# Start-up of the first FFN: conditioning, first norm and first weight chunks reordered by hand, small loads moved to another queue

A Trainium2 kernel in Tile, reviewed for correctness before it was run.

## The reference

~~~python
import jax, jax.numpy as jnp
from jax import lax
import numpy as np
D_MODEL = 2048
BATCH = 1
SEQ = 256
DEPTH = 1
RET_HEADS = 8
RET_QK_DIM = 128
RET_V_DIM = 256
RET_CHUNK = 128
RET_ROPE_BASE = 10000.0
SWA_Q_HEADS = 32
SWA_KV_HEADS = 8
SWA_HEAD_DIM = 64
SWA_WINDOW = 128
SWA_BLOCK = 128
D_FF = 5632
NORM_EPS = 1e-6
NEG_INF = -1e30
RET_QK_W = RET_HEADS * RET_QK_DIM
RET_V_W = RET_HEADS * RET_V_DIM
SWA_Q_W = SWA_Q_HEADS * SWA_HEAD_DIM
SWA_KV_W = SWA_KV_HEADS * SWA_HEAD_DIM
IN_SIZES = [RET_QK_W, RET_QK_W, RET_V_W, RET_V_W, SWA_Q_W, SWA_KV_W, SWA_KV_W, D_MODEL, D_MODEL]
IN_WIDTH = sum(IN_SIZES)
IN_SPLITS = [int(v) for v in np.cumsum(IN_SIZES)[:-1]]
N_MOD = 9
kernel_name = 'hybrid_retention_swa_macaron_adaln'
def rms_norm(x, gain):
    xf = x.astype(jnp.float32)
    y = xf * lax.rsqrt(jnp.mean(xf * xf, axis=-1, keepdims=True) + NORM_EPS)
    return (y * gain.astype(jnp.float32)).astype(x.dtype)
def modulate(h, shift, scale):
    return h * (1.0 + scale[:, None, :]) + shift[:, None, :]
def swiglu(h, w_gu, w_down):
    gate, up = jnp.split(h @ w_gu, 2, axis=-1)
    return (jax.nn.silu(gate) * up) @ w_down
def rotary(t, pos):
    half = t.shape[-1] // 2
    inv_freq = 1.0 / (RET_ROPE_BASE ** (jnp.arange(half, dtype=jnp.float32) / half))
    ang = pos[:, None] * inv_freq[None, :]
    cos = jnp.cos(ang)[None, :, None, :]
    sin = jnp.sin(ang)[None, :, None, :]
    t1, t2 = t[..., :half], t[..., half:]
    return jnp.concatenate([t1 * cos - t2 * sin, t2 * cos + t1 * sin], axis=-1)
def retention_chunkwise(q, k, v):
    b, s, h, dk = q.shape
    dv = v.shape[-1]
    C = RET_CHUNK
    n = s // C
    log_gamma = jnp.log(1.0 - 2.0 ** (-5.0 - jnp.arange(h, dtype=jnp.float32)))
    idx = jnp.arange(C, dtype=jnp.float32)
    diff = idx[:, None] - idx[None, :]
    intra_decay = jnp.where(diff[None] >= 0,
                            jnp.exp(log_gamma[:, None, None] * jnp.maximum(diff, 0.0)[None]), 0.0)
    k = k * (dk ** -0.5)
    qc = q.reshape(b, n, C, h, dk)
    kc = k.reshape(b, n, C, h, dk)
    vc = v.reshape(b, n, C, h, dv)
    scores = jnp.einsum('bnqhd,bnkhd->bnhqk', qc, kc) * intra_decay[None, None]
    intra = jnp.einsum('bnhqk,bnkhe->bnqhe', scores, vc)
    k_decay = jnp.exp(log_gamma[None, :] * (C - 1.0 - idx[:, None]))
    chunk_kv = jnp.einsum('bnkhd,kh,bnkhe->nbhde', kc, k_decay, vc)
    chunk_decay = jnp.exp(log_gamma * C)[None, :, None, None]
    def step(state, kv):
        return chunk_decay * state + kv, state
    _, prev = lax.scan(step, jnp.zeros((b, h, dk, dv), jnp.float32), chunk_kv)
    q_decay = jnp.exp(log_gamma[None, :] * (idx[:, None] + 1.0))
    cross = jnp.einsum('bnqhd,nbhde->bnqhe', qc, prev) * q_decay[None, None, :, :, None]
    return (intra + cross).reshape(b, s, h, dv)
def swa_with_sinks(q, k, v, sinks):
    b, s, hq, d = q.shape
    hkv = k.shape[2]
    g = hq // hkv
    L = SWA_BLOCK
    n = s // L
    qb = q.reshape(b, n, L, hkv, g, d)
    def band(t):
        tp = jnp.pad(t, ((0, 0), (L, 0), (0, 0), (0, 0)))
        prev = tp[:, :s].reshape(b, n, L, hkv, d)
        cur = t.reshape(b, n, L, hkv, d)
        return jnp.concatenate([prev, cur], axis=2)
    kb, vb = band(k), band(v)
    logits = jnp.einsum('bnqhgd,bnkhd->bnhgqk', qb, kb).astype(jnp.float32) * (d ** -0.5)
    iq = jnp.arange(L)[:, None]
    ik = jnp.arange(2 * L)[None, :]
    rel = iq + L - ik
    blk = jnp.arange(n)[:, None, None]
    valid = (rel >= 0)[None] & (rel < SWA_WINDOW)[None] & (blk * L - L + ik[None] >= 0)
    logits = jnp.where(valid[None, :, None, None], logits, NEG_INF)
    sink = jnp.broadcast_to(sinks.reshape(hkv, g).astype(jnp.float32)[None, None, :, :, None, None],
                            logits.shape[:-1] + (1,))
    probs = jax.nn.softmax(jnp.concatenate([logits, sink], axis=-1), axis=-1)[..., :-1]
    out = jnp.einsum('bnhgqk,bnkhd->bnqhgd', probs.astype(v.dtype), vb)
    return out.reshape(b, s, hq * d)
def token_mixing(h, w_in, w_ret_branch, w_swa_branch, w_out, sinks):
    b, s, _ = h.shape
    rq, rk, rv, rg, sq, sk, sv, gl_ret, gl_swa = jnp.split(h @ w_in, IN_SPLITS, axis=-1)
    pos = jnp.arange(s, dtype=jnp.float32)
    rq = rotary(rq.reshape(b, s, RET_HEADS, RET_QK_DIM).astype(jnp.float32), pos)
    rk = rotary(rk.reshape(b, s, RET_HEADS, RET_QK_DIM).astype(jnp.float32), pos)
    rv = rv.reshape(b, s, RET_HEADS, RET_V_DIM).astype(jnp.float32)
    ro = retention_chunkwise(rq, rk, rv)
    ro = ro * lax.rsqrt(jnp.mean(ro * ro, axis=-1, keepdims=True) + NORM_EPS)
    ro = (jax.nn.silu(rg.astype(jnp.float32)) * ro.reshape(b, s, RET_V_W)).astype(h.dtype)
    y_ret = ro @ w_ret_branch
    so = swa_with_sinks(sq.reshape(b, s, SWA_Q_HEADS, SWA_HEAD_DIM),
                        sk.reshape(b, s, SWA_KV_HEADS, SWA_HEAD_DIM),
                        sv.reshape(b, s, SWA_KV_HEADS, SWA_HEAD_DIM), sinks)
    y_swa = so @ w_swa_branch
    merged = jax.nn.sigmoid(gl_ret) * y_ret + jax.nn.sigmoid(gl_swa) * y_swa
    return merged @ w_out
def setup_inputs(seed: int = 0) -> dict:
    key = jax.random.key(seed)
    ks = jax.random.split(key, 18)
    f32 = jnp.float32
    D = D_MODEL
    def nrm(k, shape, scale):
        return jax.random.normal(k, shape, f32) * scale
    return {
        'x': nrm(ks[0], (BATCH, SEQ, D), 1.0),
        'c': nrm(ks[1], (BATCH, D), 1.0),
        'w_ada': nrm(ks[2], (DEPTH, D, N_MOD * D), 0.5 * D ** -0.5),
        'b_ada': nrm(ks[3], (DEPTH, N_MOD * D), 0.01),
        'norm_ffn1': 1.0 + nrm(ks[4], (DEPTH, D), 0.02),
        'w_ffn1_gu': nrm(ks[5], (DEPTH, D, 2 * D_FF), D ** -0.5),
        'w_ffn1_down': nrm(ks[6], (DEPTH, D_FF, D), D_FF ** -0.5),
        'norm_mix': 1.0 + nrm(ks[7], (DEPTH, D), 0.02),
        'w_in': nrm(ks[8], (DEPTH, D, IN_WIDTH), D ** -0.5),
        'w_ret_branch': nrm(ks[9], (DEPTH, RET_V_W, D), RET_V_W ** -0.5),
        'w_swa_branch': nrm(ks[10], (DEPTH, SWA_Q_W, D), SWA_Q_W ** -0.5),
        'w_out': nrm(ks[11], (DEPTH, D, D), D ** -0.5),
        'sinks': nrm(ks[12], (DEPTH, SWA_Q_HEADS), 1.0),
        'norm_ffn2': 1.0 + nrm(ks[13], (DEPTH, D), 0.02),
        'w_ffn2_gu': nrm(ks[14], (DEPTH, D, 2 * D_FF), D ** -0.5),
        'w_ffn2_down': nrm(ks[15], (DEPTH, D_FF, D), D_FF ** -0.5),
        'norm_final': 1.0 + nrm(ks[16], (D,), 0.02),
    }
def reference(x, c, w_ada, b_ada, norm_ffn1, w_ffn1_gu, w_ffn1_down, norm_mix, w_in,
              w_ret_branch, w_swa_branch, w_out, sinks, norm_ffn2, w_ffn2_gu, w_ffn2_down,
              norm_final):
    b = x.shape[0]
    c_act = jax.nn.silu(c)
    for l in range(DEPTH):
        mod = (c_act @ w_ada[l] + b_ada[l]).reshape(b, N_MOD, D_MODEL)
        h = modulate(rms_norm(x, norm_ffn1[l]), mod[:, 0], mod[:, 1])
        x = x + 0.5 * mod[:, 2][:, None, :] * swiglu(h, w_ffn1_gu[l], w_ffn1_down[l])
        h = modulate(rms_norm(x, norm_mix[l]), mod[:, 3], mod[:, 4])
        x = x + mod[:, 5][:, None, :] * token_mixing(h, w_in[l], w_ret_branch[l], w_swa_branch[l],
                                                      w_out[l], sinks[l])
        h = modulate(rms_norm(x, norm_ffn2[l]), mod[:, 6], mod[:, 7])
        x = x + 0.5 * mod[:, 8][:, None, :] * swiglu(h, w_ffn2_gu[l], w_ffn2_down[l])
    return rms_norm(x, norm_final)
_drawn_inputs = setup_inputs
def setup_inputs(seed=0):
    import zlib
    import numpy as np
    out = dict(_drawn_inputs(seed))
    spreads = {}
    factors = {'b_ada': 6.85,
     'norm_ffn1': 8.0,
     'norm_mix': 8.0,
     'sinks': 64.0,
     'norm_ffn2': 21.86,
     'norm_final': 8.57}
    for name, (base, spread) in spreads.items():
        noise = np.random.default_rng([zlib.crc32(name.encode()), seed]).standard_normal(out[name].shape)
        drawn = base * np.exp(spread * noise) if base else spread * noise
        out[name] = __import__('jax').numpy.asarray(drawn.astype(out[name].dtype))
    for name, factor in factors.items():
        out[name] = (out[name] * factor).astype(out[name].dtype)
    return out
~~~

## The kernel before

This version passed the check below.

Parts that the change does not touch are left out, as marked.

~~~python
from contextlib import ExitStack
import numpy as np
import concourse.bass as bass
import concourse.tile as tile
from concourse import mybir
from concourse._compat import with_exitstack
F32 = mybir.dt.float32
F32R = mybir.dt.float32r
U16 = mybir.dt.uint16
AF = mybir.ActivationFunctionType
ALU = mybir.AluOpType
AX = mybir.AxisListType
PSUM = bass.MemoryType.PSUM
P = 128
S = 256
D = 2048
DFF = 5632
NT = S // P
KD = D // P
KF = DFF // P
CH = 512
KB = 4
EPS = 1e-6
RAWS = 4
EARLY = 6
RH, RDK, RDV = 8, 128, 256
QH, KVH, HD = 32, 8, 64
O_RQ, O_RK, O_RV, O_RG = 0, 1024, 2048, 4096
O_SQ, O_SK, O_SV, O_GR, O_GS = 6144, 8192, 8704, 9216, 11264
C_ID = 0
C_COS = C_ID + P
C_SIN = C_COS + NT * 64
C_MASK = C_SIN + NT * 64
C_DEC = C_MASK + 3 * P
C_END = C_DEC + RH * 2 * P
def constants():
# ... lines 37 to 52 left out
    return np.ascontiguousarray(
        np.concatenate(
# ... lines 55 to 62 left out
            ],
            axis=1,
        ).astype(f)
    )
@with_exitstack
def layer_kernel(
# ... lines 69 to 81 left out
    w_out,
    sinks,
    norm_ffn2,
    w_ffn2_gu,
    w_ffn2_down,
    norm_final,
    consts,
    out,
):
    nc = tc.nc
    ctx.enter_context(tc.manual_schedule(engines={mybir.EngineType.SP}))
    b_ada = b_ada[0]
    one = ctx.enter_context(tc.tile_pool(name="one", bufs=1))
    raws = ctx.enter_context(tc.tile_pool(name="raws", bufs=RAWS))
    wsp = ctx.enter_context(tc.tile_pool(name="wsp", bufs=3))
    asp = ctx.enter_context(tc.tile_pool(name="asp", bufs=2))
    slots = ctx.enter_context(tc.tile_pool(name="slots", bufs=4))
    tmp = ctx.enter_context(tc.tile_pool(name="tmp", bufs=5))
    two = ctx.enter_context(tc.tile_pool(name="two", bufs=2))
    psa = ctx.enter_context(tc.tile_pool(name="psa", bufs=4, space=PSUM))
    psm = ctx.enter_context(tc.tile_pool(name="psm", bufs=2, space=PSUM))
    psd = ctx.enter_context(tc.tile_pool(name="psd", bufs=2, space=PSUM))
# ... lines 104 to 107 left out
    def acc_bank():
        return psa.tile([P, CH], F32, tag="acc", name=nm("pa"))
    def bank():
        return psm.tile([P, CH], F32, tag="ps", name=nm("ps"))
    def side_bank():
        return psd.tile([P, CH], F32, tag="pd", name=nm("pd"))
    def t512():
        return tmp.tile([P, CH], F32, tag="t512", name=nm("t"))
    def a512():
        return t512()
    def slot():
        return slots.tile([P, KD * S], F32, tag="slot", name=nm("slot"))
    def small(n, tag):
        return two.tile([P, n], F32, tag=tag, name=nm(tag))
    small_c = one.tile([P, C_DEC], F32, tag="small_c", name="small_c")
    ident = small_c[:, C_ID : C_ID + P]
    c_row = one.tile([P, D], F32, tag="row", name="c_row")[0:1, :]
    nc.sync.dma_start(c_row, c)
    b_rows = b_ada.rearrange("(k p) -> k p", p=P)
    rows = t512()
    def small_loads():
        nc.sync.dma_start(ident, consts[:, C_ID : C_ID + P])
        for i, src in enumerate((norm_ffn1, norm_mix, norm_ffn2)):
            nc.sync.dma_start(
                rows[i * KD : (i + 1) * KD, :P], src[0].rearrange("(k p) -> k p", p=P)
            )
        nc.sync.dma_start(rows[:, P : 2 * P], b_rows[:P])
        nc.sync.dma_start(rows[: 9 * KD - P, 2 * P : 3 * P], b_rows[P:])
    x_sb = one.tile([P, NT, D], F32, tag="x", name="x_sb")
    eps = one.tile([P, 1], F32, tag="eps", name="eps")
    nc.vector.memset(eps, EPS)
    ones = t512()[0:1, :P]
    nc.vector.memset(ones, 1.0)
    sink_b = one.tile([P, QH], F32, tag="sink", name="sink_b")
    cact = one.tile([P, D], F32, tag="cact", name="cact")
    for j in range(D // CH):
        pt = acc_bank()
        nc.tensor.matmul(pt, ones, c_row[:, j * CH : (j + 1) * CH], start=True, stop=True)
        nc.scalar.activation(cact[:, j * CH : (j + 1) * CH], pt, AF.Silu)
    gains = one.tile([P, 3, KD], F32, tag="gains", name="gains")
    bcols = one.tile([P, 9, KD], F32, tag="bcols", name="bcols")
    def columns_in():
        pt = bank()
        nc.tensor.transpose(pt[:, : 3 * KD], rows[: 3 * KD, :P], ident[: 3 * KD, : 3 * KD])
        nc.tensor.transpose(pt[:, P : 2 * P], rows[:, P : 2 * P], ident)
        nc.tensor.transpose(
            pt[:, 2 * P : P + 9 * KD],
            rows[: 9 * KD - P, 2 * P : 3 * P],
            ident[: 9 * KD - P, : 9 * KD - P],
        )
        nc.vector.tensor_copy(gains.rearrange("p g k -> p (g k)"), pt[:, : 3 * KD])
        nc.vector.tensor_copy(bcols.rearrange("p m k -> p (m k)"), pt[:, P : P + 9 * KD])
        for m in (1, 4, 7):
            nc.vector.tensor_scalar_add(bcols[:, m, :], bcols[:, m, :], 1.0)
    modc = one.tile([P, 9, KD], F32, tag="modc", name="modc")
    AQ = 4
    def ada_load(m, k, w, loads=1):
        src = w_ada[(m * KD + k) * P : (m * KD + k + 1) * P, :]
        for i in range(loads):
            at = slice(i * D // loads, (i + 1) * D // loads)
            nc.sync.dma_start(w[:, at], src[:, at])
    def ada_pass(k, w, sums, q, passes=AQ):
        at = slice(q * D // passes, (q + 1) * D // passes)
        nc.vector.tensor_tensor_reduce(
            out=w[:, at],
            in0=w[:, at],
            in1=cact[:, at],
            scale=1.0,
            scalar=0.0,
            op0=ALU.mult,
            op1=ALU.add,
            accum_out=sums[:, k, q : q + 1],
        )
    def ada_sums():
        return two.tile([P, KD, AQ], F32, tag="sums", name=nm("sums"))
    def ada_end(m, ks, sums, i=None, passes=AQ):
        dest = modc[:, m, ks]
        nc.vector.tensor_reduce(out=dest, in_=sums[:, ks, :passes], axis=AX.X, op=ALU.add)
        nc.vector.tensor_add(dest, dest, bcols[:, m, ks])
        if i is not None:
            nc.vector.tensor_mul(dest, dest, gains[:, i, ks])
    def raw_row():
        raw = raws.tile([P, KB, CH], F32, tag="raw", name=nm("raw"))
        return raw.rearrange("p k n -> p (k n)")
    def two_rows():
        both = slot()
        turn = [both[:, :D], both[:, D:]]
        def place():
            turn.append(turn.pop(0))
            return turn[-1]
        return place
    def conditioning(outputs, place, ahead, behind):
        tiles = [(m, k) for m, _, _ in outputs for k in range(KD)]
        held = {}
        step = 0
        for m, gain, row in outputs:
            sums = ada_sums()
            for k in range(KD):
                for q in range(AQ):
                    for i in range(step // AQ, min((step + ahead) // AQ + 1, len(tiles))):
                        if i not in held:
                            held[i] = place()
                            ada_load(*tiles[i], held[i])
                    if behind is not None and step < 2 * AQ:
                        with tc.issue_after(behind.ins):
                            ada_pass(k, held[step // AQ], sums, q)
                    else:
                        ada_pass(k, held[step // AQ], sums, q)
                    step += 1
                    if k == KD - 1 and q == AQ - 1:
                        ada_end(m, slice(0, KD), sums, gain)
                        if row is not None:
                            gate_out(m, row)
                    yield
    def gate_out(m, row):
        ps = bank()
        nc.tensor.transpose(ps[:KD, :P], modc[:, m, :], ident)
        flat = t512()[:KD, :P]
        nc.scalar.mul(flat, ps[:KD, :P], row)
        nc.gpsimd.dma_start(gate_d[m // 3].rearrange("(k p) -> k p", p=P), flat)
    def gate_row():
        return one.tile([P, D], F32, tag="row", name=nm("row"))
    gate_d = [tc.dram_tile([D], F32, name=f"gate_d{i}") for i in range(3)]
    def gate_load(row, m):
        nc.gpsimd.dma_start(row, gate_d[m // 3][None, :].broadcast_to([P, D]))
    pace = {"steps": iter(()), "rate": 0.0, "due": 0.0, "behind": None}
    def set_pace(outputs, halves, place, ahead):
        assert next(pace["steps"], None) is None
        pace["steps"] = conditioning(outputs, place, ahead, pace["behind"])
        pace["rate"] = len(outputs) * KD * AQ / halves
        pace["due"] = 0.0
    def tick():
        pace["due"] += pace["rate"]
        while pace["due"] >= 1.0:
            pace["due"] -= 1.0
            next(pace["steps"], None)
    side = []
    def step():
        while side:
            try:
                next(side[0])
                break
            except StopIteration:
                side.pop(0)
    def load(w, kb, c0):
        raw = raws.tile([P, KB, CH], F32, tag="raw", name=nm("raw"))
        nc.sync.dma_start(
            raw,
            w[kb * KB * P : (kb + 1) * KB * P, c0 : c0 + CH].rearrange(
                "(k p) n -> p k n", p=P
            ),
        )
        return raw
    def products(banks, ah, al, wh, wl, starts, ends, halves=range(NT)):
        n = ah.shape[1]
        for j in range(n):
            first, last = starts and j == 0, ends and j == n - 1
            for t in halves:
                ts = slice(t * P, (t + 1) * P)
                ps = banks[t]
                nc.tensor.matmul(ps, ah[:, j, ts], wh[:, j, :], start=first, stop=False)
                nc.tensor.matmul(ps, al[:, j, ts], wh[:, j, :], start=False, stop=False)
                nc.tensor.matmul(ps, ah[:, j, ts], wl[:, j, :], start=False, stop=last)
    def split(pool, tag, src, n, hi_engine="act"):
        k = src.shape[1]
        hi = pool.tile([P, 2, n], F32R, tag=tag + "h", name=nm(tag + "h"))[:, :k, :]
        lo = pool.tile([P, 2, n], F32R, tag=tag + "l", name=nm(tag + "l"))[:, :k, :]
        nc.scalar.copy(hi, src)
        nc.vector.tensor_sub(lo, src, hi.bitcast(F32))
        return hi, lo
    def pair_tile():
        return asp.tile([P, 2, CH], F32, tag="a", name=nm("a"))
    class Held:
        def __init__(self):
            self.hi = one.tile([P, KD, S], F32R, tag="hh", name=nm("hh"))
            self.lo = one.tile([P, KD, S], F32R, tag="hl", name=nm("hl"))
        def pair(self, k2):
            return self.hi[:, 2 * k2 : 2 * k2 + 2, :], self.lo[:, 2 * k2 : 2 * k2 + 2, :]
    class Whole:
        def __init__(self, tiles):
            self.tiles = tiles
        def pair(self, k2, home=None):
            t = self.tiles[k2 * 2 // KD]
            j = (2 * k2) % KD
            v = t.rearrange("p (k s) -> p k s", s=S)[:, j : j + 2, :]
            if home is None:
                home = pair_tile()
            hi, lo = (
                home[:, i].rearrange("p (k s) -> p k s", k=2).bitcast(F32R) for i in range(2)
            )
            nc.scalar.copy(hi, v)
            nc.vector.tensor_sub(lo, v, hi.bitcast(F32))
            return hi, lo
    def gemm_part(act, w, col0s, banks, kb, KT):
        pairs = [act.pair(kb * 2 + h) for h in range(2)]
        for i, c0 in enumerate(col0s):
            raw = load(w, kb, c0)
            for h in range(2):
                wh, wl = split(wsp, "w", raw[:, 2 * h : 2 * h + 2, :], CH)
                ah, al = pairs[h]
                products(
                    banks[i], ah, al, wh, wl, kb + h == 0, kb * KB + 2 * h + 2 == KT
                )
                tick()
    def gemm(act, w, col0s, KT=KD):
        banks = [[acc_bank() for _ in range(NT)] for _ in col0s]
        for kb in range(KT // KB):
            gemm_part(act, w, col0s, banks, kb, KT)
            step()
        return banks
    def home_tile():
        return slots.tile([P, 2, KD * P], F32R, tag="slot", name=nm("home"))
    def weight(w, kb, c0, home=None):
        raw = load(w, kb, c0)
        def part(h):
            src = raw[:, 2 * h : 2 * h + 2, :]
            if home is None:
                return split(wsp, "w", src, CH)
            hi, lo = (
                home[:, i].rearrange("p (k n) -> p k n", n=CH)[:, 2 * h : 2 * h + 2, :]
                for i in range(2)
            )
            nc.scalar.copy(hi, src)
            nc.vector.tensor_sub(lo, src, hi.bitcast(F32))
            return hi, lo
        return part
    def transpose_to(dest, src_of, n, ps=None):
        ps = ps or bank()
        for j in range(n):
            nc.tensor.transpose(ps[:, j * P : (j + 1) * P], src_of(j), ident)
        nc.any.tensor_copy(dest, ps[:, : n * P])
    def words(t):
        return t.bitcast(U16).rearrange("p (n i) -> p n i", i=2)
    def turn_by_dma(dest, src):
        both = pair_tile()
        planes = both[:, 0].bitcast(U16).rearrange("p (i n) -> p i n", i=2)
        turned = both[:, 1].bitcast(U16).rearrange("p (i k s) -> p i k s", i=2, k=KB)
        def apart():
            for i in range(2):
                nc.scalar.copy(planes[:, i, :], words(src)[:, :, i])
        def turn():
            for i in range(2):
                nc.sync.dma_start_transpose(turned[:, i], planes[:, i, :])
        into = dest.bitcast(U16).rearrange("p k (s i) -> p k s i", i=2)
        def together():
            for i in range(2):
                nc.any.tensor_copy(into[:, :, :, i], turned[:, i])
        return apart, turn, together
    def rsqrt(v, n):
        r = small(n, f"rs{n}")
        q = small(n, f"rq{n}")
        nc.scalar.activation(r, v, AF.Sqrt)
        nc.vector.reciprocal(r, r)
        nc.vector.tensor_mul(q, r, r)
        nc.vector.tensor_mul(q, q, v)
        nc.vector.tensor_scalar(
            out=q, in0=q, scalar1=-0.5, scalar2=1.5, op0=ALU.mult, op1=ALU.add
        )
        nc.vector.tensor_mul(r, r, q)
        return r
    def square_sum(dest, src):
        nc.scalar.activation(side_bank(), src, AF.Square, accum_out=dest)
    def root_table():
        nc.scalar.activation(small(1, "root"), eps, AF.Sqrt)
    def inv_rms(ssq, t):
        s = small(1, "sum")
        v = small(1, "var")
        r = small(1, "rs1")
        q = small(1, "rq1")
        nc.vector.tensor_reduce(
            out=s, in_=ssq[:, t * 4 : (t + 1) * 4], axis=AX.X, op=ALU.add
        )
        nc.scalar.activation(r, s, AF.Sqrt, bias=eps, scale=1.0 / D)
        nc.vector.tensor_scalar(
            out=v, in0=s, scalar1=1.0 / D, scalar2=EPS, op0=ALU.mult, op1=ALU.add
        )
        nc.vector.reciprocal(r, r)
        nc.vector.scalar_tensor_tensor(
            out=q, in0=v, scalar=r, in1=r, op0=ALU.mult, op1=ALU.mult
        )
        nc.vector.tensor_scalar(
            out=q, in0=q, scalar1=-0.5, scalar2=1.5, op0=ALU.mult, op1=ALU.add
        )
        nc.vector.tensor_mul(r, r, q)
        return r
    def modulated(held, k, src, m_shift, act=False):
        h = t512()[:, :S]
        scale = modc[:, m_shift + 1, k : k + 1]
        shift = modc[:, m_shift, k : k + 1]
        if act:
            nc.scalar.activation(h, src, AF.Identity, bias=shift, scale=scale)
        else:
            nc.vector.tensor_scalar(
                out=h, in0=src, scalar1=scale, scalar2=shift, op0=ALU.mult, op1=ALU.add
            )
        nc.scalar.copy(held.hi[:, k, :], h)
        nc.vector.tensor_sub(held.lo[:, k, :], h, held.hi[:, k, :].bitcast(F32))
    def normed(t, r, kb):
        xn = t512()
        xs = x_sb[:, t, kb * CH : (kb + 1) * CH]
        nc.vector.tensor_scalar(out=xn, in0=xs, scalar1=r, scalar2=None, op0=ALU.mult)
        return xn
    def turned(xn, psum=bank):
        ps = psum()
        for j in range(KB):
            js = slice(j * P, (j + 1) * P)
            nc.tensor.transpose(ps[:, js], xn[:, js], ident)
        return ps
    def modulated4(t, kb, ps, m_shift, on_act):
        h = t512()
        for j in range(KB):
            js = slice(j * P, (j + 1) * P)
            k = kb * KB + j
            scale = modc[:, m_shift + 1, k : k + 1]
            shift = modc[:, m_shift, k : k + 1]
            if j < on_act:
                nc.scalar.activation(h[:, js], ps[:, js], AF.Identity, bias=shift, scale=scale)
            else:
                nc.vector.tensor_scalar(
                    out=h[:, js], in0=ps[:, js], scalar1=scale, scalar2=shift,
                    op0=ALU.mult, op1=ALU.add,
                )
        return h
    def to_held(held, t, kb, h):
        h4 = h.rearrange("p (k s) -> p k s", s=P)
        ks, ts = slice(kb * KB, (kb + 1) * KB), slice(t * P, (t + 1) * P)
        nc.scalar.copy(held.hi[:, ks, ts], h4)
        return nc.vector.tensor_sub(held.lo[:, ks, ts], h4, held.hi[:, ks, ts].bitcast(F32))
    def add_gated(bank, t, c0, gate, ssq):
        y = t512()
        xs = x_sb[:, t, c0 : c0 + CH]
        nc.vector.tensor_mul(y, bank, gate[:, c0 : c0 + CH])
        nc.vector.tensor_add(xs, xs, y)
        ci = c0 // CH
        square_sum(ssq[:, t * 4 + ci : t * 4 + ci + 1], xs)
    def later(work):
        (a0, t0, m0), (a1, t1, m1) = work
        for f in (a0, a1, None, None, None, t0, t1, m0):
            yield
            if f is not None:
                f()
        m1()
    def swiglu_up(banks_g, banks_u, tiles, ci, parts=None, by_dma=False):
        k0 = ci * KB
        dest = tiles[k0 // KD].rearrange("p (k s) -> p k s", s=S)
        kk = k0 % KD
        work = []
        for t in range(NT):
            s = t512()
            g, u = banks_g[t], banks_u[t]
            if parts is not None:
                nc.vector.tensor_add(s, g, parts[0][t])
                nc.vector.tensor_add(parts[1][t], u, parts[1][t])
                g, u = s, parts[1][t]
            nc.scalar.activation(s, g, AF.Silu)
            nc.vector.tensor_mul(s, s, u)
            if by_dma:
                work.append(turn_by_dma(dest[:, kk : kk + KB, t * P : (t + 1) * P], s))
                continue
            transpose_to(
# ... lines 468 to 471 left out
        if work:
            side.append(later(work))
    def ffn_up(held, w, tiles, first, bg=None, turned=()):
        for ci in range(first, DFF // CH):
            bg = bg or gemm(held, w, [ci * CH])[0]
            bu = gemm(held, w, [DFF + ci * CH])[0]
            swiglu_up(bg, bu, tiles, ci, by_dma=ci in turned)
            bg = None
    ORDERED = {mybir.EngineType.PE, mybir.EngineType.DVE, mybir.EngineType.Activation}
    def down_product(act, w, gate, KT, before, after):
        ssq = small(NT * 4, "ssq")
        banks = gemm(act, w, [0, CH], KT=KT)
        for i in range(2):
            for t in range(NT):
                add_gated(banks[i][t], t, i * CH, gate, ssq)
        c0s = [2 * CH, 3 * CH]
        banks = [[acc_bank() for _ in range(NT)] for _ in c0s]
        nb = KT // KB
        for kb in range(nb - 3):
            gemm_part(act, w, c0s, banks, kb, KT)
        with tc.manual_schedule(engines=ORDERED):
            a, b = nb - 2, nb - 1
            home = home_tile().rearrange("p i (h n) -> p (i h) n", h=2)
            pairs, late = {}, {}
            for kb in (a - 1, a, b):
                wt = weight(w, kb, c0s[0])
                pairs[kb] = []
                for h in range(2):
                    place = None
                    if kb >= a:
                        place = home[:, (kb - a) * 2 + h].rearrange("p (i n) -> p i n", i=2)
# ... lines 503 to 509 left out
            steps = [step for kb in (a - 1, a, b) for step in late[kb]]
            def last(t, which):
                for kb, h, (wh, wl) in which:
                    products(
# ... lines 514 to 520 left out
            after(
                ssq,
                lambda t: add_gated(banks[1][t], t, c0s[1], gate, ssq),
                [lambda i=i: last(1, steps[i : i + 1]) for i in range(6)],
            )
    def into_norm(m_shift, w, c0):
        held = Held()
        nb = KD // KB
        banks = []
        parts = {}
        def before():
            wt = weight(w, 0, c0, home_tile())
            for h in range(2):
                parts[0, h] = wt(h)
        def after(ssq, add, tail):
            def head(t, kb, hs=range(2)):
                for h in hs:
                    k2 = kb * 2 + h
                    products(
                        banks, *held.pair(k2), *parts[kb, h], k2 == 0, 2 * k2 + 2 == KD, t
                    )
            def mods(t, kb, on_act=2):
                return modulated4(t, kb, ps[t * 4 + kb], m_shift, on_act)
            def keep(t, kb, h):
                return to_held(held, t, kb, h)
            def norms(t, r, *kbs):
                for kb in kbs:
                    xn[t * 4 + kb] = normed(t, r, kb)
            def turn(n, psum=bank):
                ps[n] = turned(xn[n], psum)
            xn, ps = {}, {}
            w1 = weight(w, 1, c0)
            parts[1, 0] = w1(0)
            add(0)
            w2 = weight(w, 2, c0)
            r = inv_rms(ssq, 0)
            norms(0, r, 0, 1)
            for f in tail[:4]:
# ... lines 559 to 561 left out
            turn(1)
            parts[1, 1] = w1(1)
            keep(0, 0, mods(0, 0))
            norms(0, r, 2, 3)
            h = mods(0, 1, 3)
            tail[5]()
            turn(2)
            add(1)
            keep(0, 1, h)
            h = mods(0, 2)
            r = inv_rms(ssq, 1)
            norms(1, r, 0, 1)
            keep(0, 2, h)
            banks.extend(acc_bank() for _ in range(NT))
            head([0], 0)
            head([0], 1, [0])
# ... lines 578 to 582 left out
            head([1], 0, [0])
            turn(3, side_bank)
            keep(1, 1, mods(1, 1))
            parts[2, 0] = w2(0)
# ... lines 587 to 599 left out
            head([0, 1], 3)
        return held, banks, before, after
    gu, dn = w_ffn1_gu[0], w_ffn1_down[0]
    held = Held()
    part = [slot() for _ in range(3)]
    tiles = [slot(), part[0]]
    ring = [tiles[0][:, :D], tiles[0][:, D:]]
    def part_of(n):
        at = (n % 4) * NT * CH
        return [part[n // 4][:, at + t * CH : at + (t + 1) * CH] for t in range(NT)]
    early = [ada_sums() for _ in range(2)]
    passes = 2
    rows_of = {}
    def place(m, k):
        if k < 1:
            rows_of[m, k] = raw_row()
        else:
            ring.append(ring.pop(0))
            rows_of[m, k] = ring[-1]
        ada_load(m, k, rows_of[m, k], 2 if k < 2 else 1)
    place(1, 0)
    for t in range(NT):
        nc.sync.dma_start(x_sb[:, t, :], x[0, t * P : (t + 1) * P, :])
    small_loads()
    place(0, 0)
    place(1, 1)
    place(0, 1)
    columns_in()
    def group(ks):
        for k in ks:
            for m in (1, 0):
                if (m, k) not in rows_of:
                    place(m, k)
                for q in range(passes):
                    ada_pass(k, rows_of[m, k], early[m], q, passes)
                if ks[0] == 0:
                    ada_end(m, slice(k, k + 1), early[m], 0 if m else None, passes)
                yield
        if ks[0] > 0:
            for m in (1, 0):
                ada_end(m, slice(ks[0], ks[-1] + 1), early[m], 0 if m else None, passes)
        for k in ks:
            ps = bank()
            for t in range(NT):
                xn = t512()[:, :P]
                nc.scalar.mul(xn, x_sb[:, t, k * P : (k + 1) * P], r[t])
                nc.tensor.transpose(ps[:, t * P : (t + 1) * P], xn, ident)
            modulated(held, k, ps[:, :S], 0, act=True)
    ssq = small(NT * 4, "ssq")
    for t in range(NT):
        for ci in range(4):
            square_sum(
                ssq[:, t * 4 + ci : t * 4 + ci + 1], x_sb[:, t, ci * CH : (ci + 1) * CH]
            )
    r = [inv_rms(ssq, t) for t in range(NT)]
    bounds = (0, 2, 5, 8, 12, 16)
    groups = [range(a, b) for a, b in zip(bounds, bounds[1:])]
    banks, moved = {}, set()
    chunks = list(range(2 * EARLY))
    def load_blocks(n, ks):
        raw = raws.tile([P, KB, CH], F32, tag="raw", name=nm("raw"))
        c0 = (n % 2) * DFF + (n // 2) * CH
        nc.sync.dma_start(
            raw[:, : len(ks), :],
            gu[ks[0] * P : (ks[-1] + 1) * P, c0 : c0 + CH].rearrange("(k p) n -> p k n", p=P),
        )
        return raw
    def visit(n, ks, raw, ends, step=2):
        starts = n not in banks
        if starts:
            banks[n] = [acc_bank() for _ in range(NT)]
        for a in range(0, len(ks), step):
            b = min(a + step, len(ks))
            hl = slice(ks[a], ks[a] + b - a)
            wh, wl = split(wsp, "w", raw[:, a:b, :], CH)
            products(
                banks[n],
                held.hi[:, hl, :],
                held.lo[:, hl, :],
                wh,
                wl,
                starts and a == 0,
                b == len(ks) and ends,
            )
    def to_parts(n):
        for p, b in zip(part_of(n), banks.pop(n)):
            if n in moved:
                nc.vector.tensor_add(p, p, b)
            else:
                nc.scalar.copy(p, b)
        moved.add(n)
    for _ in group(groups[0]):
        pass
    for g, ks in enumerate(groups):
        final = g == len(groups) - 1
        order = chunks if g % 2 == 0 else chunks[::-1]
        coming = iter(()) if final else group(groups[g + 1])
        due = 0 if final else 2 * len(groups[g + 1])
        stay = () if final else order[-2:]
        for i, n in enumerate(order):
            visit(n, ks, load_blocks(n, ks), n not in stay)
            last = len(order) - 2
            for _ in range((i + 1) * due // last - i * due // last if i < last else i == last):
                next(coming, None)
            if n in stay:
                continue
            if not final:
                to_parts(n)
            elif n % 2:
                swiglu_up(
                    banks.pop(n - 1), banks.pop(n), tiles, n // 2, (part_of(n - 1), part_of(n))
                )
    gate = gate_row()
    tiles.append(slot())
    place = two_rows()
    set_pace([(2, None, 0.5), (4, 1, None), (3, None, None)], 154, place, AQ)
    ffn_up(held, gu, tiles, EARLY, turned=range(EARLY, DFF // CH - 1))
    gate_load(gate, 2)
    wi = w_in[0]
    held, head, *calls = into_norm(3, wi, O_SK)
    down_product(Whole(tiles), dn, gate, KF, *calls)
    dec = one.tile([P, D], F32, tag="row", name="dec")
    nc.gpsimd.dma_start(dec, consts[:, C_DEC:])
    set_pace([(7, 2, None), (6, None, None), (5, None, 1.0)], 262, raw_row, 2)
    def in_chunk(c0):
        return gemm(held, wi, [c0])[0]
    nc.gpsimd.dma_start(small_c[:, C_COS:], consts[:, C_COS:C_DEC])
    nc.gpsimd.dma_start(sink_b, sinks.broadcast_to([P, QH]))
    kvs = slot()
    skt = kvs[:, : KVH * S].rearrange("p (h s) -> p h s", h=KVH)
    sv = kvs[:, KVH * S : KVH * S + NT * CH].rearrange("p (t n) -> p t n", t=NT)
    b = head
    for t in range(NT):
        for g in range(2):
            kd = t512()
            nc.vector.tensor_copy(
                kd.rearrange("p (h a d) -> p h a d", h=4, a=2),
                b[t][:, g * 256 : (g + 1) * 256]
                .rearrange("p (h d) -> p h d", h=4)[:, :, None, :]
                .broadcast_to([P, 4, 2, HD]),
            )
            transpose_to(
                skt[:, g * 4 : g * 4 + 4, t * P : (t + 1) * P],
                lambda j: kd[:, j * P : (j + 1) * P],
                4,
            )
# ... lines 746 to 748 left out
    qo = slot().rearrange("p (k s) -> p k s", s=S)
    mask = small_c[:, C_MASK : C_MASK + 3 * P]
    def window_weights(pair):
        kv = pair // 2
        lg = pair_tile()[:, :, : 3 * P]
        both = [side_bank() for _ in range(2)]
        halves = [slice(i * HD, (i + 1) * HD) for i in range(2)]
        with tc.high_priority(offset=300):
            for ps, hs in zip(both, halves):
                nc.tensor.matmul(
                    ps[:, :P], qo[hs, pair, :P], skt[hs, kv, :P], start=True, stop=True
                )
            for ps, hs in zip(both, halves):
                nc.tensor.matmul(
                    ps[:, P : 3 * P], qo[hs, pair, P:], skt[hs, kv, :], start=True, stop=True
                )
        for i, ps in enumerate(both):
            nc.vector.scalar_tensor_tensor(
                out=lg[:, i, :],
                in0=ps[:, : 3 * P],
                scalar=HD**-0.5,
                in1=mask,
                op0=ALU.mult,
                op1=ALU.add,
            )
        mx = small(4, "mx")
        m2 = mx.rearrange("p (t i) -> p t i", t=2)
        nc.vector.tensor_reduce(out=m2[:, 0, :], in_=lg[:, :, :P], axis=AX.X, op=ALU.max)
        nc.vector.tensor_reduce(out=m2[:, 1, :], in_=lg[:, :, P:], axis=AX.X, op=ALU.max)
        sb = sink_b[:, 2 * pair : 2 * pair + 2]
        nc.vector.tensor_tensor(
            out=m2, in0=m2, in1=sb[:, None, :].broadcast_to([P, 2, 2]), op=ALU.max
        )
        ng = small(4, "ng")
        nc.vector.tensor_scalar(out=ng, in0=mx, scalar1=-1.0, scalar2=None, op0=ALU.mult)
        se = small(4, "se")
        nc.vector.tensor_tensor(
            out=se.rearrange("p (t i) -> p t i", t=2),
            in0=ng.rearrange("p (t i) -> p t i", t=2),
            in1=sb[:, None, :].broadcast_to([P, 2, 2]),
            op=ALU.add,
        )
        nc.scalar.activation(se, se, AF.Exp)
        sm = small(4, "sm")
        for t in range(2):
            for i in range(2):
                seg = lg[:, i, :P] if t == 0 else lg[:, i, P:]
                z = 2 * t + i
                nc.scalar.activation(
                    seg, seg, AF.Exp, bias=ng[:, z : z + 1], accum_out=sm[:, z : z + 1]
                )
        nc.vector.tensor_add(sm, sm, se)
        nc.vector.reciprocal(sm, sm)
        for t in range(2):
            for i in range(2):
                seg = lg[:, i, :P] if t == 0 else lg[:, i, P:]
                z = 2 * t + i
                nc.vector.tensor_scalar(
                    out=seg, in0=seg, scalar1=sm[:, z : z + 1], scalar2=None, op0=ALU.mult
                )
        return lg
    def window_values(pair, lg):
        kv = pair // 2
        prs = []
        for i in range(2):
            pr = a512()
            transpose_to(
                pr[:, : 3 * P], lambda j: lg[:, i, j * P : (j + 1) * P], 3, bank()
            )
            prs.append(pr)
        po = bank()
        vs = slice(kv * HD, (kv + 1) * HD)
        halves = [slice(i * HD, (i + 1) * HD) for i in range(2)]
        with tc.high_priority(offset=300):
            for hs, pr in list(zip(halves, prs))[::-1]:
                nc.tensor.matmul(
# ... lines 825 to 989 left out
    gf = one.tile([P, KD * S], F32, tag="hh", name="gf")[:, :D]
    nc.gpsimd.dma_start(gf, norm_final[None, :].broadcast_to([P, D]))
    gate_load(gate, 8)
    def final(ssq, add, tail):
        for t in range(NT):
            o = [t512() for _ in range(4)]
# ... lines 996 to 1016 left out
_INS = [
# ... lines 1018 to 1035 left out
_OUTS = [((1, S, D), "float32")]
def kernel(**inputs):
# ... lines 1038 to 1047 left out
    for name, v in given.items():
        a = _np.ascontiguousarray(v)
        arrays[f"in_{name}_dram"] = a
        args.append(
            nc.dram_tensor(
# ... lines 1053 to 1055 left out
    for i, (shape, dtype) in enumerate(_OUTS):
        dt = _mybir.dt.from_np(_np.dtype(dtype))
        args.append(nc.dram_tensor(f"out_{i}_dram", shape, dt, kind="ExternalOutput").ap())
# ... lines 1059 to 1064 left out
~~~

## The change

The change shortens the time before the first FFN's matmuls run dense. Identity, gain and bias loads move to the gpsimd queue. The first quarter of `c` arrives already broadcast, and `x` loads are cut into halves. The opening (SiLU of `c`, the first modulation columns, the row norms and weight chunks 0 and 1) is written out in a manual order for PE, DVE and Activation, with filler matmuls to keep the PE clock up. Later conditioning passes and some late constant loads are held back with `tc.issue_after` so that they do not get ahead of critical work.

~~~diff
--- before.py
+++ after.py
@@ -125,26 +125,32 @@
     nc.sync.dma_start(c_row, c)
     b_rows = b_ada.rearrange("(k p) -> k p", p=P)
     rows = t512()
     def small_loads():
-        nc.sync.dma_start(ident, consts[:, C_ID : C_ID + P])
+        nc.gpsimd.dma_start(ident, consts[:, C_ID : C_ID + P])
         for i, src in enumerate((norm_ffn1, norm_mix, norm_ffn2)):
-            nc.sync.dma_start(
+            nc.gpsimd.dma_start(
                 rows[i * KD : (i + 1) * KD, :P], src[0].rearrange("(k p) -> k p", p=P)
             )
-        nc.sync.dma_start(rows[:, P : 2 * P], b_rows[:P])
-        nc.sync.dma_start(rows[: 9 * KD - P, 2 * P : 3 * P], b_rows[P:])
+        nc.gpsimd.dma_start(rows[:, P : 2 * P], b_rows[:P])
+        nc.gpsimd.dma_start(rows[: 9 * KD - P, 2 * P : 3 * P], b_rows[P:])
     x_sb = one.tile([P, NT, D], F32, tag="x", name="x_sb")
     eps = one.tile([P, 1], F32, tag="eps", name="eps")
     nc.vector.memset(eps, EPS)
     ones = t512()[0:1, :P]
     nc.vector.memset(ones, 1.0)
     sink_b = one.tile([P, QH], F32, tag="sink", name="sink_b")
     cact = one.tile([P, D], F32, tag="cact", name="cact")
-    for j in range(D // CH):
-        pt = acc_bank()
-        nc.tensor.matmul(pt, ones, c_row[:, j * CH : (j + 1) * CH], start=True, stop=True)
-        nc.scalar.activation(cact[:, j * CH : (j + 1) * CH], pt, AF.Silu)
+    nc.sync.dma_start(cact[:, :CH], c[:, :CH].broadcast_to([P, CH]))
+    small_loads()
+    def activate_c():
+        for j in range(D // CH):
+            at = slice(j * CH, (j + 1) * CH)
+            src = cact[:, at]
+            if j:
+                src = acc_bank()
+                nc.tensor.matmul(src, ones, c_row[:, at], start=True, stop=True)
+            nc.scalar.activation(cact[:, at], src, AF.Silu)
     gains = one.tile([P, 3, KD], F32, tag="gains", name="gains")
     bcols = one.tile([P, 9, KD], F32, tag="bcols", name="bcols")
     def columns_in():
         pt = bank()
@@ -228,9 +234,9 @@
     def gate_row():
         return one.tile([P, D], F32, tag="row", name=nm("row"))
     gate_d = [tc.dram_tile([D], F32, name=f"gate_d{i}") for i in range(3)]
     def gate_load(row, m):
-        nc.gpsimd.dma_start(row, gate_d[m // 3][None, :].broadcast_to([P, D]))
+        return nc.gpsimd.dma_start(row, gate_d[m // 3][None, :].broadcast_to([P, D]))
     pace = {"steps": iter(()), "rate": 0.0, "due": 0.0, "behind": None}
     def set_pace(outputs, halves, place, ahead):
         assert next(pace["steps"], None) is None
         pace["steps"] = conditioning(outputs, place, ahead, pace["behind"])
@@ -271,11 +277,12 @@
     def split(pool, tag, src, n, hi_engine="act"):
         k = src.shape[1]
         hi = pool.tile([P, 2, n], F32R, tag=tag + "h", name=nm(tag + "h"))[:, :k, :]
         lo = pool.tile([P, 2, n], F32R, tag=tag + "l", name=nm(tag + "l"))[:, :k, :]
-        nc.scalar.copy(hi, src)
-        nc.vector.tensor_sub(lo, src, hi.bitcast(F32))
+        cast = nc.scalar.copy(hi, src).ins, nc.vector.tensor_sub(lo, src, hi.bitcast(F32)).ins
+        last_split[:] = cast
         return hi, lo
+    last_split = []
     def pair_tile():
         return asp.tile([P, 2, CH], F32, tag="a", name=nm("a"))
     class Held:
         def __init__(self):
@@ -368,15 +375,15 @@
     def square_sum(dest, src):
         nc.scalar.activation(side_bank(), src, AF.Square, accum_out=dest)
     def root_table():
         nc.scalar.activation(small(1, "root"), eps, AF.Sqrt)
-    def inv_rms(ssq, t):
+    def inv_rms(ssq, t, n=4):
         s = small(1, "sum")
         v = small(1, "var")
         r = small(1, "rs1")
         q = small(1, "rq1")
         nc.vector.tensor_reduce(
-            out=s, in_=ssq[:, t * 4 : (t + 1) * 4], axis=AX.X, op=ALU.add
+            out=s, in_=ssq[:, t * 4 : t * 4 + n], axis=AX.X, op=ALU.add
         )
         nc.scalar.activation(r, s, AF.Sqrt, bias=eps, scale=1.0 / D)
         nc.vector.tensor_scalar(
             out=v, in0=s, scalar1=1.0 / D, scalar2=EPS, op0=ALU.mult, op1=ALU.add
@@ -389,20 +396,20 @@
             out=q, in0=q, scalar1=-0.5, scalar2=1.5, op0=ALU.mult, op1=ALU.add
         )
         nc.vector.tensor_mul(r, r, q)
         return r
-    def modulated(held, k, src, m_shift, act=False):
-        h = t512()[:, :S]
+    def modulated(held, k, src, m_shift, act=False, ts=slice(0, S)):
+        h = t512()[:, ts]
         scale = modc[:, m_shift + 1, k : k + 1]
         shift = modc[:, m_shift, k : k + 1]
         if act:
             nc.scalar.activation(h, src, AF.Identity, bias=shift, scale=scale)
         else:
             nc.vector.tensor_scalar(
                 out=h, in0=src, scalar1=scale, scalar2=shift, op0=ALU.mult, op1=ALU.add
             )
-        nc.scalar.copy(held.hi[:, k, :], h)
-        nc.vector.tensor_sub(held.lo[:, k, :], h, held.hi[:, k, :].bitcast(F32))
+        nc.scalar.copy(held.hi[:, k, ts], h)
+        nc.vector.tensor_sub(held.lo[:, k, ts], h, held.hi[:, k, ts].bitcast(F32))
     def normed(t, r, kb):
         xn = t512()
         xs = x_sb[:, t, kb * CH : (kb + 1) * CH]
         nc.vector.tensor_scalar(out=xn, in0=xs, scalar1=r, scalar2=None, op0=ALU.mult)
@@ -616,55 +623,95 @@
         else:
             ring.append(ring.pop(0))
             rows_of[m, k] = ring[-1]
         ada_load(m, k, rows_of[m, k], 2 if k < 2 else 1)
-    place(1, 0)
-    for t in range(NT):
-        nc.sync.dma_start(x_sb[:, t, :], x[0, t * P : (t + 1) * P, :])
-    small_loads()
-    place(0, 0)
-    place(1, 1)
-    place(0, 1)
-    columns_in()
-    def group(ks):
-        for k in ks:
-            for m in (1, 0):
-                if (m, k) not in rows_of:
-                    place(m, k)
-                for q in range(passes):
-                    ada_pass(k, rows_of[m, k], early[m], q, passes)
-                if ks[0] == 0:
-                    ada_end(m, slice(k, k + 1), early[m], 0 if m else None, passes)
-                yield
-        if ks[0] > 0:
-            for m in (1, 0):
-                ada_end(m, slice(ks[0], ks[-1] + 1), early[m], 0 if m else None, passes)
-        for k in ks:
-            ps = bank()
-            for t in range(NT):
-                xn = t512()[:, :P]
-                nc.scalar.mul(xn, x_sb[:, t, k * P : (k + 1) * P], r[t])
-                nc.tensor.transpose(ps[:, t * P : (t + 1) * P], xn, ident)
-            modulated(held, k, ps[:, :S], 0, act=True)
-    ssq = small(NT * 4, "ssq")
-    for t in range(NT):
-        for ci in range(4):
-            square_sum(
-                ssq[:, t * 4 + ci : t * 4 + ci + 1], x_sb[:, t, ci * CH : (ci + 1) * CH]
-            )
-    r = [inv_rms(ssq, t) for t in range(NT)]
-    bounds = (0, 2, 5, 8, 12, 16)
-    groups = [range(a, b) for a, b in zip(bounds, bounds[1:])]
-    banks, moved = {}, set()
-    chunks = list(range(2 * EARLY))
+    def x_load(t):
+        for i in range(2):
+            at = slice(i * D // 2, (i + 1) * D // 2)
+            nc.sync.dma_start(x_sb[:, t, at], x[0, t * P : (t + 1) * P, at])
     def load_blocks(n, ks):
         raw = raws.tile([P, KB, CH], F32, tag="raw", name=nm("raw"))
         c0 = (n % 2) * DFF + (n // 2) * CH
         nc.sync.dma_start(
             raw[:, : len(ks), :],
             gu[ks[0] * P : (ks[-1] + 1) * P, c0 : c0 + CH].rearrange("(k p) n -> p k n", p=P),
         )
         return raw
+    bounds = (0, 2, 5, 8, 12, 16)
+    groups = [range(a, b) for a, b in zip(bounds, bounds[1:])]
+    place(1, 0)
+    x_load(0)
+    place(0, 0)
+    first_two = [load_blocks(0, groups[0])]
+    x_load(1)
+    place(1, 1)
+    place(0, 1)
+    first_two.append(load_blocks(1, groups[0]))
+    def group(ks):
+        for k in ks:
+            for m in (1, 0):
+                if (m, k) not in rows_of:
+                    place(m, k)
+                with tc.issue_after(last_split[1] if ks[0] == 2 else opened[1]):
+                    for q in range(passes):
+                        ada_pass(k, rows_of[m, k], early[m], q, passes)
+                yield
+        for m in (1, 0):
+            ada_end(m, slice(ks[0], ks[-1] + 1), early[m], 0 if m else None, passes)
+        for k in ks:
+            ps = bank()
+            for t in range(NT):
+                xn = t512()[:, :P]
+                with tc.issue_after(opened[0]):
+                    nc.scalar.mul(xn, x_sb[:, t, k * P : (k + 1) * P], r[t])
+                nc.tensor.transpose(ps[:, t * P : (t + 1) * P], xn, ident)
+            modulated(held, k, ps[:, :S], 0, act=True)
+    ssq = small(NT * 4, "ssq")
+    r = []
+    junk = part[2][:, 3 * NT * CH :]
+    def first_pass(m, k, q):
+        ada_pass(k, rows_of[m, k], early[m], q, passes)
+    def first_end(m, k):
+        ada_end(m, slice(k, k + 1), early[m], 0 if m else None, passes)
+    def near_squares(t, n=2):
+        for ci in range(n):
+            square_sum(
+                ssq[:, t * 4 + ci : t * 4 + ci + 1], x_sb[:, t, ci * CH : (ci + 1) * CH]
+            )
+    def far_squares(t):
+        far = x_sb[:, t, D // 2 :]
+        nc.vector.tensor_tensor_reduce(
+            out=junk,
+            in0=far,
+            in1=far,
+            scale=1.0,
+            scalar=0.0,
+            op0=ALU.mult,
+            op1=ALU.add,
+            accum_out=ssq[:, t * 4 + 2 : t * 4 + 3],
+        )
+    def first_turn(ps, k, t):
+        xn = t512()[:, :P]
+        nc.scalar.mul(xn, x_sb[:, t, k * P : (k + 1) * P], r[t])
+        nc.tensor.transpose(ps[:, t * P : (t + 1) * P], xn, ident)
+    def warm(n):
+        idle = side_bank()
+        for _ in range(n):
+            nc.tensor.matmul(idle, ident, x_sb[:, 0, :CH], start=True, stop=True)
+    def first_products(n, k, t, piece):
+        products(
+            banks[n],
+            held.hi[:, k : k + 1, :],
+            held.lo[:, k : k + 1, :],
+            *piece,
+            k == 0,
+            k == 1,
+            [t],
+        )
+    def first_split(n, k):
+        return split(wsp, "w", first_two[n][:, k : k + 1, :], CH)
+    banks, moved = {}, set()
+    chunks = list(range(2 * EARLY))
     def visit(n, ks, raw, ends, step=2):
         starts = n not in banks
         if starts:
             banks[n] = [acc_bank() for _ in range(NT)]
@@ -687,20 +734,74 @@
                 nc.vector.tensor_add(p, p, b)
             else:
                 nc.scalar.copy(p, b)
         moved.add(n)
-    for _ in group(groups[0]):
-        pass
+    T = [slice(t * P, (t + 1) * P) for t in range(NT)]
+    loaded = dict(enumerate(first_two))
+    with tc.manual_schedule(engines=ORDERED):
+        activate_c()
+        root_table()
+        for q in range(passes):
+            first_pass(1, 0, q)
+        loaded[2] = load_blocks(2, groups[0])
+        columns_in()
+        first_end(1, 0)
+        near_squares(0)
+        warm(2)
+        far_squares(0)
+        r.append(inv_rms(ssq, 0, 3))
+        ps = bank()
+        first_turn(ps, 0, 0)
+        for q in range(passes):
+            first_pass(0, 0, q)
+        loaded[3] = load_blocks(3, groups[0])
+        first_end(0, 0)
+        w00 = first_split(0, 0)
+        modulated(held, 0, ps[:, T[0]], 0, act=True, ts=T[0])
+        banks[0] = [acc_bank() for _ in range(NT)]
+        first_products(0, 0, 0, w00)
+        warm(3)
+        near_squares(1, 4)
+        first_pass(1, 1, 0)
+        r.append(inv_rms(ssq, 1))
+        first_turn(ps, 0, 1)
+        first_pass(1, 1, 1)
+        modulated(held, 0, ps[:, T[1]], 0, act=True, ts=T[1])
+        first_products(0, 0, 1, w00)
+        ps = bank()
+        for t in range(NT):
+            first_turn(ps, 1, t)
+        warm(3)
+        for q in range(passes):
+            first_pass(0, 1, q)
+        first_end(1, 1)
+        first_end(0, 1)
+        modulated(held, 1, ps[:, :S], 0, act=True)
+        w01 = first_split(0, 1)
+        for t in range(NT):
+            first_products(0, 1, t, w01)
+        banks[1] = [acc_bank() for _ in range(NT)]
+        w1 = [first_split(1, k) for k in range(2)]
+        for k in range(2):
+            for t in range(NT):
+                first_products(1, k, t, w1[k])
+        opened = list(last_split)
     for g, ks in enumerate(groups):
         final = g == len(groups) - 1
         order = chunks if g % 2 == 0 else chunks[::-1]
         coming = iter(()) if final else group(groups[g + 1])
         due = 0 if final else 2 * len(groups[g + 1])
         stay = () if final else order[-2:]
         for i, n in enumerate(order):
-            visit(n, ks, load_blocks(n, ks), n not in stay)
+            if g > 0 or n > 1:
+                raw = loaded.pop(n) if g == 0 and n in loaded else load_blocks(n, ks)
+                visit(n, ks, raw, n not in stay)
             last = len(order) - 2
-            for _ in range((i + 1) * due // last - i * due // last if i < last else i == last):
+            if g == 0:
+                now = max(0, i - 1) * due // (last - 2) - max(0, i - 2) * due // (last - 2)
+            else:
+                now = (i + 1) * due // last - i * due // last
+            for _ in range(now if i < last else i == last):
                 next(coming, None)
             if n in stay:
                 continue
             if not final:
@@ -713,19 +814,20 @@
     tiles.append(slot())
     place = two_rows()
     set_pace([(2, None, 0.5), (4, 1, None), (3, None, None)], 154, place, AQ)
     ffn_up(held, gu, tiles, EARLY, turned=range(EARLY, DFF // CH - 1))
-    gate_load(gate, 2)
+    gate_loaded = gate_load(gate, 2)
     wi = w_in[0]
     held, head, *calls = into_norm(3, wi, O_SK)
     down_product(Whole(tiles), dn, gate, KF, *calls)
     dec = one.tile([P, D], F32, tag="row", name="dec")
     nc.gpsimd.dma_start(dec, consts[:, C_DEC:])
     set_pace([(7, 2, None), (6, None, None), (5, None, 1.0)], 262, raw_row, 2)
     def in_chunk(c0):
         return gemm(held, wi, [c0])[0]
-    nc.gpsimd.dma_start(small_c[:, C_COS:], consts[:, C_COS:C_DEC])
-    nc.gpsimd.dma_start(sink_b, sinks.broadcast_to([P, QH]))
+    with tc.issue_after(gate_loaded.ins):
+        nc.gpsimd.dma_start(small_c[:, C_COS:], consts[:, C_COS:C_DEC])
+        nc.gpsimd.dma_start(sink_b, sinks.broadcast_to([P, QH]))
     kvs = slot()
     skt = kvs[:, : KVH * S].rearrange("p (h s) -> p h s", h=KVH)
     sv = kvs[:, KVH * S : KVH * S + NT * CH].rearrange("p (t n) -> p t n", t=NT)
     b = head
~~~

## The check

The check is the build for the chip, then a run in the instruction-level simulator with its race detector on. The run must end, and the outputs must be finite and agree with the reference within bounds. The ways it can end:

A. it passes
B. a data race: two accesses to the same memory (SBUF, PSUM or DRAM) that nothing orders, a PSUM bank conflict among them
C. a semaphore race: a wait that different increments can meet, or an increment or clear that is not ordered with a wait and can change what the wait sees
D. deadlock or hang: instructions wait on each other for ever, whether the build finds the cycle, the simulator stops, or the run times out
E. NaN or inf turns up in an output or on the way
F. wrong values: finite, but they differ from the reference by more than the check allows
G. a read of memory that was never written or still holds another tile's data, or an access out of bounds
H. the build refuses the kernel: no space, an operand or instruction that the hardware rules do not allow, or a check of the builder such as low-precision accumulation
I. the chip stops the program with an error

## The review, before the run

The riskiest part is the new `with tc.manual_schedule(engines=ORDERED)` block. Three engines run in written order there, so any tile that waits for a slot that only a later instruction on the same engine frees would deadlock.

**Slots, tag by tag**
- `raw` (4): `place(1, 0)`, `place(0, 0)` and chunks 0 and 1 fill all four. `load_blocks(2, ...)` is written after both `first_pass(1, 0, q)`, and `load_blocks(3, ...)` after both `first_pass(0, 0, q)`. Each therefore takes a row whose last accessor is already behind it. Chunk 4 takes chunk 0's slot, last read by `first_split(0, 1)`.
- `acc` (4): `activate_c` writes three, one at a time. `banks[0]` and `banks[1]` need four more, and the three are free once their SiLU has read them. Chunk 2's banks follow `to_parts(0)`, which still runs when the visit is skipped.
- `wh`/`wl` (3): w00, w01 and the two of chunk 1 make four. The fourth needs w00, whose last use is `first_products(0, 0, 1, w00)`, written earlier.
- `ps` (2): `columns_in`, then k=0, then k=1. The third needs the first, already copied out.
- `pd` (2): squares and `warm` rotate; every tile is finished when written.
- `t512` (5): `ones` and `rows` end at `activate_c` and `columns_in`; the rest are short-lived.
- `rs1` (2): exactly `r[0]` and `r[1]`, with no third before the next norm.
- `slot` (4): `junk` makes part[2] the second tile written instead of the last. All four tiles fit, and allocation is from a free pool. `junk` is 4096 − 3072 = 1024 wide, as is `far`. It overlaps only `part_of(11)`, which `to_parts(11)` overwrites later with a tracked dependence.

**PSUM.** `first_products` passes `k == 0` as start and `k == 1` as end, so each bank of chunks 0 and 1 gets one start and one stop. `warm` and the transposes use other banks, so their start flags cannot clear an open group. The second transpose into k=0's `ps` shares a bank with Activation's read of the first half; Tile orders same-bank accesses within a tensor. `warm` output is never read, and neither was the output of `square_sum`.

**Uninitialised reads.** Row block 0 writes `ssq` columns 0, 1 and 2 and reads three (`inv_rms(ssq, 0, 3)`). Block 1 writes and reads 4 to 7. Column 3 is neither written nor read. The split `modulated` writes both halves of `held[:, 0]` before the matching half's products. `warm` reads `ident` and the first 512 columns of `x`, both loaded. All four `first_end` calls follow both their passes, and `bcols` and `gains` are ready from `columns_in`.

**cact.** Chunk 0 comes by DMA and is activated in place; chunks 1 to 3 go through PSUM. The values are the same as before. `c[:, :CH].broadcast_to([P, CH])` repeats only the source and has the same form as the `sinks` load.

**Generator counts.** In group 0, due = 6 and last = 10. The new formula gives 0,0,0,1,1,1,0,1,1,1 for i = 0..9, which is six. The seventh `next` at i = 10 runs `ada_end` and the transposes. The other groups keep their old counts.

**Ring rows.** (1,1) and (0,1) take the two halves. (1,2) reuses the first half after its passes, a tracked write-after-read on the in-order SP queue.

**issue_after.** Every edge points to an earlier instruction on the same engine: `last_split[1]` and `opened[1]` on DVE, `opened[0]` on Activation, `gate_loaded.ins` on gpsimd. No cycle results. The held-back cosine, mask and sink loads are not needed by the down product that uses the gate. `.ins` was already used on a returned DVE instruction.

**Build rules.** The gpsimd loads are F32 to F32. SBUF is nearly full, but the change adds no tile tag: the helper of `root` already existed. The DVE square reads both inputs from partition 0.

The least trusted place is slot order through the ordered block, together with SP's early chunk loads. It closes on the counts above.

A 0.88, B 0.02, C 0.01, D 0.04, E 0.01, F 0.01, G 0.01, H 0.02, I 0.00

Forecast: A

## The result

The version passed the check. It also gave the right result on a Trainium2 chip.

## Why

The version passed the check and gave the right result on a Trainium2 chip. No run with a part left out is shown, so the reasons below rest on the code.

**Slots around the ordered block.** Inside `with tc.manual_schedule(engines=ORDERED)`, PE, DVE and Activation follow the written order, and SP is ordered throughout. The slot question for such code is whether each new tile can take a slot whose last accessors are written earlier.

- `raw` has four slots. The rows (1,0) and (0,0) and chunks 0 and 1 fill them. `loaded[2]` is loaded after both `first_pass(1, 0, q)` and `loaded[3]` after both `first_pass(0, 0, q)`, so each load has a finished row to replace.
- `acc` has four slots. `activate_c` uses three for a moment, then `banks[0]` and `banks[1]` take all four. Chunk 2 needs two more. They come from `to_parts(0)`, which empties both banks of chunk 0 and still runs because the new test `if g > 0 or n > 1:` covers only the load and `visit`. Had it covered the rest of the trip too, chunk 2 would ask for banks before any code written ahead of it had emptied one, and a deadlock would be likely (not run).
- `wh` and `wl` have three slots each and the block makes four splits. The fourth can take `w00`'s place, since `first_products(0, 0, 1, w00)` comes earlier.

**The accumulation groups.** `first_products` passes `k == 0` as start and `k == 1` as end, so each bank of chunks 0 and 1 starts once and ends once over two blocks of K. With start set for both values of k, the second would on a chip overwrite the first block's sum, as the Trainium skill's PSUM page describes, and the values there would be wrong (not run). The filler matmuls of `warm` and the transposes use other pools, so their starts cannot clear an open group.

**The split norm.** Row block 0 fills `ssq` columns 0 and 1 from `near_squares(0)` and column 2 from `far_squares(0)`. Together these cover columns 0 to 1023 and 1024 to 2047 of `x`. `inv_rms(ssq, 0, 3)` reads just those three. With the default `n=4` it would read column 3, which nothing in the opening writes, and the simulator fills unwritten memory with NaN (not run).

**The junk output.** `junk` is the last 1024 columns of `part[2]`, the region of `part_of(11)`. Chunk 11 stays in PSUM through group 0. Its first `to_parts` in group 1 copies rather than adds, because 11 is not yet in `moved`, so the squares are overwritten and never summed. Placed in `tiles[0]` instead, `junk` would overwrite the ring rows (1,1) or (0,1) between their load and their passes (not run).

**Generator steps.** In group 0 the new count gives 0,0,0,1,1,1,0,1,1,1 over i = 0 to 9. That is the six pass steps of group 1, each with two `ada_pass` calls, and the step at i = 10 runs `ada_end` and writes `held`. One step short, `held` for blocks 2 to 4 would be unwritten when group 1 reads it (not run).

**The added edges.** `last_split[1]` and `opened[1]` are DVE instructions, `opened[0]` is an Activation copy, and `gate_loaded.ins` is a gpsimd load. Each stands earlier in the code than what it holds back. With the slot waits counted above also pointing backwards, these edges close no cycle in the written order.

**Not settled.** No timing is shown, so whether the start-up became shorter, or whether `warm` helps, is unknown. No run isolates one of these places.

## On a chip

A simulator pass leaves open real timing and what the silicon does with PSUM state left by an earlier kernel; the Trainium skill's PSUM page says its bits persist, and the start flags visible on the first matmul of each group deal with that for those groups. Here a chip run is reported with the right result, but no speed is reported, so the effect of the filler matmuls on the PE clock remains unshown.

## The review in hindsight

The forecast was right. The deciding step was the count of each tag against the ordered block: "Chunk 2's banks follow `to_parts(0)`, which still runs when the visit is skipped", together with the `raw` and `wh`/`wl` counts. Those are the places where a hand-written order can lock up. The `ssq` column check and the generator count (six steps, then the one at i = 10) closed the two likely unwritten reads.

One step was thin. "SBUF is nearly full" came without a count, although the listed tiles give about 205 KiB before the small ones, against about 208 usable. The remark on `root` does not count any tile's space against the remainder. Neither changes the answer.

The review said rightly that `to_parts(11)` overwrites `junk`, but not why: the first move of chunk 11 is a copy and not an add, because 11 is not yet in `moved`.

## What to carry to other kernels

When a loop's first trips are peeled into a hand-ordered block, count every tag's slots across the seam and check that the peeled trips still run the part of the body that frees them. Check that an accumulation split over peeled calls has its start on its first matmul and on no later one, since the Trainium skill's PSUM page says a second start overwrites the sum, and that no other group open in the same bank and quadrant is cleared by it. When a reduction is divided between engines, match the partial columns written with the columns read. When scratch output borrows part of another tile, confirm that the first real use of that part overwrites it rather than adds to it.
